# A change to a kernel

A Trainium2 kernel in raw Bass. Each change is traced through the code before it is run; then its result is given, and at the end why.

## The inputs

From the reference program:

~~~python
D_MODEL = 1024
BATCH = 1
SEQ = 512
DEPTH = 1
CHUNK = 64
N_MIXERS = 2
N_GDN_LAYERS = (DEPTH + N_MIXERS - 1) // N_MIXERS
N_SB_LAYERS = DEPTH // N_MIXERS
GDN_HEAD_DIM = 128
GDN_QK_HEADS = D_MODEL // GDN_HEAD_DIM
GDN_V_HEADS = 2 * GDN_QK_HEADS
GDN_KEY_DIM = GDN_QK_HEADS * GDN_HEAD_DIM
GDN_VAL_DIM = GDN_V_HEADS * GDN_HEAD_DIM
GDN_CONV_DIM = 2 * GDN_KEY_DIM + GDN_VAL_DIM
GDN_IN_DIM = GDN_CONV_DIM + GDN_VAL_DIM + 2 * GDN_V_HEADS
CONV_WIDTH = 4
SB_HEAD_DIM = 64
SB_HEADS = D_MODEL // SB_HEAD_DIM
Q_BLOCK = 128
FFN_HIDDEN = -(-(8 * D_MODEL) // (3 * 256)) * 256
EPS = 1e-6
kernel_name = "hybrid_gdn_stickbreaking_trunk"
_drawn_inputs = setup_inputs
def setup_inputs(seed: int = 0) -> dict:
    key = jax.random.key(seed)
    ks = jax.random.split(key, 20)
    nrm = jax.random.normal
    f32 = jnp.float32
    x = nrm(ks[0], (BATCH, SEQ, D_MODEL), f32)
    gdn_w_in = nrm(ks[1], (N_GDN_LAYERS, D_MODEL, GDN_IN_DIM), f32) * D_MODEL ** -0.5
    gdn_conv_w = nrm(ks[2], (N_GDN_LAYERS, GDN_CONV_DIM, CONV_WIDTH), f32) * CONV_WIDTH ** -0.5
    gdn_a_log = jnp.log(jax.random.uniform(ks[3], (N_GDN_LAYERS, GDN_V_HEADS), f32, 1.0, 16.0))
    dt = jnp.exp(jax.random.uniform(ks[4], (N_GDN_LAYERS, GDN_V_HEADS), f32,
                                    math.log(1e-3), math.log(1e-1)))
    gdn_dt_bias = dt + jnp.log(-jnp.expm1(-dt))
    gdn_norm_w = 1.0 + 0.02 * nrm(ks[5], (N_GDN_LAYERS, GDN_HEAD_DIM), f32)
    gdn_w_out = nrm(ks[6], (N_GDN_LAYERS, GDN_VAL_DIM, D_MODEL), f32) * GDN_VAL_DIM ** -0.5
    sb_w_qkv = nrm(ks[7], (N_SB_LAYERS, D_MODEL, 3 * D_MODEL), f32) * D_MODEL ** -0.5
    sb_w_o = nrm(ks[8], (N_SB_LAYERS, D_MODEL, D_MODEL), f32) * D_MODEL ** -0.5
    mix_norm_w = 1.0 + 0.02 * nrm(ks[9], (DEPTH, D_MODEL), f32)
    ffn_norm_w = 1.0 + 0.02 * nrm(ks[10], (DEPTH, D_MODEL), f32)
    ffn_w_gate = nrm(ks[11], (DEPTH, D_MODEL, FFN_HIDDEN), f32) * D_MODEL ** -0.5
    ffn_w_up = nrm(ks[12], (DEPTH, D_MODEL, FFN_HIDDEN), f32) * D_MODEL ** -0.5
    ffn_w_down = nrm(ks[13], (DEPTH, FFN_HIDDEN, D_MODEL), f32) * FFN_HIDDEN ** -0.5
    final_norm_w = 1.0 + 0.02 * nrm(ks[14], (D_MODEL,), f32)
    return {"x": x, "gdn_w_in": gdn_w_in, "gdn_conv_w": gdn_conv_w, "gdn_a_log": gdn_a_log,
            "gdn_dt_bias": gdn_dt_bias, "gdn_norm_w": gdn_norm_w, "gdn_w_out": gdn_w_out,
            "sb_w_qkv": sb_w_qkv, "sb_w_o": sb_w_o, "mix_norm_w": mix_norm_w,
            "ffn_norm_w": ffn_norm_w, "ffn_w_gate": ffn_w_gate, "ffn_w_up": ffn_w_up,
            "ffn_w_down": ffn_w_down, "final_norm_w": final_norm_w}
def setup_inputs(seed=0):
    import zlib
    import numpy as np
    out = dict(_drawn_inputs(seed))
    spreads = {}
    factors = {'gdn_norm_w': 4.45, 'mix_norm_w': 2.993, 'ffn_norm_w': 4.415, 'final_norm_w': 2.871}
    for name, (base, spread) in spreads.items():
        noise = np.random.default_rng([zlib.crc32(name.encode()), seed]).standard_normal(out[name].shape)
        drawn = base * np.exp(spread * noise) if base else spread * noise
        out[name] = __import__('jax').numpy.asarray(drawn.astype(out[name].dtype))
    for name, factor in factors.items():
        out[name] = (out[name] * factor).astype(out[name].dtype)
    return out
~~~

## The kernel

This version passes the check below. Parts that the changes do not touch are left out, as marked.

~~~python
from contextlib import ExitStack
import numpy as np
import concourse.bass as bass
from concourse import mybir
F32 = mybir.dt.float32
F32R = mybir.dt.float32r
ALU = mybir.AluOpType
ACT = mybir.ActivationFunctionType
P = 128
D = 1024
T = 512
NT = T // P
KD = D // P
HEADS = 16
GROUPS = HEADS // 2
CONV = 4
PADC = CONV - 1
FFN = 2816
KF = FFN // P
EPS = 1e-6
CONV_DIM = 4096
VAL = 2048
KO = VAL // P
LEVELS = (1, 2, 3, 4, 5, 6, 7)
IDENT, INCL, STRICT, PAIR = range(4)
LEVEL0 = 4
NCONST = LEVEL0 + len(LEVELS)
K_G, K_GC, K_NEG_EGC, K_DEC, K_EGL, K_BETA = range(6)
HALF = 4
RING = 4
SLOT_K = 6
UNITS_GROUP = 12
U_OUT = GROUPS * UNITS_GROUP
U_FFN = U_OUT + 4 * KD
U_DOWN = U_FFN + 4 * KF
DOWN_K = (6, 6, 5, 5)
Z_SLICES, QKV_SLICES = 16, 32
FILL = {"y0": 3, "y1": 0}
for _l in LEVELS:
    FILL[f"p{_l}"] = 1
    FILL[f"x{_l}"] = 1
FILL["p1"] = 2
FILL.update({"t": 4, "r": 5, "f": 4})
for _t in range(NT):
    FILL[f"z{_t}"] = 1
    FILL[f"s{_t}"] = 1
FILL.update({"kn": 4, "kk": 0, "end": 48})
FILL_LAST = {"y0": 8, "y1": 2}
for _l in LEVELS:
    FILL_LAST[f"p{_l}"] = 2 if _l > 3 else 0
    FILL_LAST[f"x{_l}"] = 2 if _l > 3 else _l // 3
FILL_LAST["p1"] = 6
FILL_LAST.update({"t": 0, "r": 1, "f": 1, "z0": 1, "s0": 1, "z1": 1, "s1": 1, "z2": 1, "s2": 0, "z3": 0, "s3": 0,
                  "kn": 3, "end": 21})
EXTRA_ROUND = {1: ((), ()), 2: ((0,), (0, 1)), 3: ((1,), (2, 3)), 4: ((2,), (4, 5)), 5: ((), (6, 7, 8, 9)),
               6: ((3,), (10, 11)), 7: ((4,), (12, 13))}
V_SILU_LEVEL = 5
NLE_SET = "natural_log_exp_and_others"
def shape_constants():
    i = np.arange(P)
    row, col = i[:, None], i[None, :]
    eye = (row == col).astype(np.float32)
    tabs = [eye, (row <= col).astype(np.float32), (row < col).astype(np.float32),
            eye - ((col == row + 1) & (row % 2 == 0)).astype(np.float32)]
    for lv in LEVELS:
        b = 1 << (lv - 1)
        off = (row // (2 * b) == col // (2 * b)) & ((row // b) % 2 == 1) & ((col // b) % 2 == 0)
        tabs.append(eye - off.astype(np.float32))
    return np.ascontiguousarray(np.stack(tabs, 1).astype(np.float32).reshape(P, NCONST * P))
def build(nc, x, w_in, conv_w, a_log, dt_bias, norm_w, w_out, mix_w, ffn_w, w_gate, w_up, w_down,
          fin_w, consts, out):
    with ExitStack() as ctx:
        def sem(name):
            return ctx.enter_context(nc.semaphore(name))
        place = [nc.sbuf_base + (-nc.sbuf_base) % 32]
        def sb(name, shape, dt=F32, at=None):
            size = 4
            for n in shape[1:]:
                size *= n
            where = place[0] if at is None else at
            if at is None:
                place[0] += -(-size // 32) * 32
            return nc.alloc_sbuf_tensor_at(name, shape, dt, offset=where)
        cst = sb("cst", [P, NCONST, P])
# ... lines 85 to 89 left out
        B_ZERO, B_EPS, B_ONE, B_QEPS = range(4)
# ... lines 91 to 110 left out
        x_at = place[0]
# ... lines 112 to 114 left out
        d_at = place[0]
        yr = sb("yr", [P, 2, NT, 2, P], F32R)
        dmat = sb("dmat", [P, 2, NT, P], at=d_at)
        dcmat = sb("dcmat", [P, 2, NT, P])
        p_at = place[0]
        pmat = sb("pmat", [P, 2, NT, P], F32R)
        fmat = sb("fmat", [P, 2, NT, P], F32R, at=p_at)
        qhat = sb("qhat", [P, 2, NT, P])
        attn = sb("attn", [P, 2, NT, P])
        kdec = sb("kdec", [P, 2, NT, P])
        qk, ktok = attn[:, 1, :, :], kdec[:, 1, :, :]
        qsq = sb("qsq", [P, T])
        ksq = sb("ksq", [P, NT, P])
        ksum = sb("ksum", [P, NT])
        rbuf = sb("rbuf", [P, 2, P])
        zbuf = sb("zbuf", [P, 2, P])
        state = sb("state", [P, 2, P])
        gates = sb("gates", [P, 6, HEADS, NT])
        gg = sb("gg", [P, 6, 2, NT])
        cwg = sb("cwg", [P, 4, CONV])
        s1 = sb("s1", [P, NT])
        rc = sb("rc", [P, NT])
        nk = sb("nk", [P, NT])
        cc = sb("cc", [P, 2, NT])
        cd = sb("cd", [P, 2, NT])
        ost_at = place[0]
        ost = sb("ost", [P, HEADS, T])
        xt_at = place[0]
        xt = sb("xt", [P, KD, T])
        assert place[0] <= nc.sbuf_usable_end, place[0]
        xs = sb("xs", [P, NT, D], at=work)
        xn = sb("xn", [P, NT, D], at=work + 16384)
        ss = sb("ss", [P, NT], at=work + 32768)
# ... lines 148 to 151 left out
        ba_hi = sb("ba_hi", [P, KD, P], F32R)
        ba_lo = sb("ba_lo", [P, KD, P], F32R)
        bat = sb("bat", [P, T])
        vrow = sb("vrow", [3 * KD + 1, P])
        alog = sb("alog", [P, HEADS])
        dtb = sb("dtb", [P, HEADS])
        ealog = sb("ealog", [P, HEADS])
        bt = sb("bt", [P, NT, HEADS])
        yt = sb("yt", [P, NT, HEADS])
        ab = sb("ab", [P, NT, HEADS])
        sp_ = sb("sp_", [P, NT, HEADS])
        gl_gc = sb("gl_gc", [P, HEADS * NT])
        o_hi = sb("o_hi", [P, KO, T], F32R, at=base)
        o_lo = sb("o_lo", [P, KO, T], F32R, at=ost_at)
        place[0] = base
        act_lo = sb("act_lo", [P, KF, T], F32R)
        h2_at = place[0]
        h2_hi = sb("h2_hi", [P, KD, T], F32R)
        h2_lo = sb("h2_lo", [P, KD, T], F32R)
        sq = sb("sq", [P, 4, T], at=place[0])
        act_hi = sb("act_hi", [P, KF, T], F32R)
        tmp = sb("tmp", [P, 2, T])
        rstd2 = sb("rstd2", [P, T])
        rstd3 = sb("rstd3", [P, NT])
        assert place[0] <= xt_at and base + 32768 <= h2_at
        yw = sb("yw", [P, 2, T], at=h2_at)
        ytok = sb("ytok", [P, NT, D], at=h2_at + 16384)
        bank = [ctx.enter_context(nc.psum_tensor(f"bank{i}", [P, T], F32)) for i in range(8)]
        b4 = [b[:, :].rearrange("p (t i) -> p t i", i=P) for b in bank]
        ident = cst[:, IDENT, :]
        def over_tiles(table):
            return cst[:, table, :].unsqueeze(1).to_broadcast([P, NT, P])
        def per_token(col, n=NT):
            return col.unsqueeze(2).to_broadcast([P, n, P])
# ... lines 186 to 210 left out
        vec_done = sem("vec_done")
        xt_in_bank = sem("xt_in_bank")
        xt_copied = sem("xt_copied")
        h_in_bank = sem("h_in_bank")
        h_hi_ready = sem("h_hi_ready")
        h_lo_ready = sem("h_lo_ready")
        ba_in_bank = sem("ba_in_bank")
        bat_copied = sem("bat_copied")
        ba_turned = sem("ba_turned")
        gate_act = sem("gate_act")
        gate_dve = sem("gate_dve")
        sums_in_bank = sem("sums_in_bank")
        bc_done = sem("bc_done")
        kk_done = sem("kk_done")
        kt_done = sem("kt_done")
        vt_done = sem("vt_done")
        p_done = sem("p_done")
        yr_done = sem("yr_done")
        xt_done = sem("xt_done")
        res_done = sem("res_done")
        yf_done = sem("yf_done")
        ks_done = sem("ks_done")
        z_done = sem("z_done")
        o_done = sem("o_done")
        sn_done = sem("sn_done")
# ... lines 236 to 303 left out
        yt_copied = sem("yt_copied")
        y_done = [sem(f"y_done{t}") for t in range(NT)]
        win = w_in.rearrange("(k p) n -> p k n", p=P)
        wov = w_out.rearrange("(k p) n -> p k n", p=P)
        wgv = w_gate.rearrange("(k p) n -> p k n", p=P)
        wuv = w_up.rearrange("(k p) n -> p k n", p=P)
        wdv = w_down.rearrange("(k p) n -> p k n", p=P)
        cwv = conv_w.rearrange("(n p) j -> p n j", p=P)
        nl = len(LEVELS)
        OUT_BANK = (6, 7, 0, 1, 6, 7, 6, 7)
        def out_source(p):
            if p < 12:
                tile, q = p // 3, p % 3
            elif p < 16:
                tile, q = p - 12, 3
            else:
                tile, q = p // 4, p % 4
            return tile, wout_raw[tile % 4][:, HALF * q:HALF * q + HALF, :], 16 * (tile // 4 + 1)
        def slices_before(fill, step):
            n = 0
            for name in fill:
                n += fill[name]
                if name == step:
                    break
            return n
        block = ctx.enter_context(nc.Block())
        @block.sync
        def _(sp):
            for t in range(NT):
                sp.dma_start(xs[:, t, :], x[t * P:(t + 1) * P, :]).then_inc(x_in[t], 16)
            sp.dma_start(ident, consts[:, IDENT * P:(IDENT + 1) * P]).then_inc(ident_in, 16)
            sp.dma_start(ba_raw[:, :, :], win[:, :, CONV_DIM + VAL + 32 - P:CONV_DIM + VAL + 32]).then_inc(ba_in, 16)
            def load_group(g, reuse):
                c = g * P
                if reuse:
                    sp.wait_ge(lo_ready, g * UNITS_GROUP - 8)
                sp.dma_start(wraw[0][:, :, 0:P], win[:, :, bass.ds(c, P)]).then_inc(w1_in[0], 16)
                sp.dma_start(wraw[0][:, :, P:2 * P], win[:, :, bass.ds(c + D, P)]).then_inc(w1_in[0], 16)
                if reuse:
                    sp.wait_ge(lo_ready, g * UNITS_GROUP - 4)
                sp.dma_start(wraw[1][:, :, :], win[:, :, bass.ds(c * 2 + 2 * D, 2 * P)]).then_inc(w1_in[1], 16)
                if reuse:
                    sp.wait_ge(lo_ready, g * UNITS_GROUP)
                sp.dma_start(wraw[2][:, :, :], win[:, :, bass.ds(c * 2 + CONV_DIM, 2 * P)]).then_inc(w1_in[2], 16)
            load_group(0, False)
            with sp.Fori(1, GROUPS) as g:
# ... lines 350 to 354 left out
            for c in range(4, KD):
                sp.wait_ge(lo_ready, U_OUT + 12 + (c - 3))
                sp.dma_start(wout_raw[c - 4][:, :, :], wov[:, :, c * P:(c + 1) * P]).then_inc(wo_in[c - 4], 16)
            def load_pair(j, half, gate_free, up_free):
                sp.wait_ge(lo_ready, gate_free)
                sp.dma_start(wraw[2 * half][:, :, :], wgv[:, :, bass.ds(j * 2 * P, 2 * P)]).then_inc(wf_in[2 * half], 16)
                sp.wait_ge(lo_ready, up_free)
                sp.dma_start(wraw[2 * half + 1][:, :, :], wuv[:, :, bass.ds(j * 2 * P, 2 * P)]).then_inc(wf_in[2 * half + 1], 16)
            load_pair(0, 0, U_OUT + 20, U_OUT + 24)
            load_pair(1, 1, U_OUT + 28, U_OUT + 32)
# ... lines 365 to 372 left out
            with sp.Fori(1, KD // 2) as i:
                for s in range(2):
                    sp.wait_ge(lo_ready, i * 8 + (U_DOWN - 8 + 4 * (s + 1)))
                    sp.dma_start(wdown_raw[s][:, :, :], wdv[:, :, bass.ds(i * 2 * P + s * P, P)]).then_inc(wd_in[s], 16)
            for t in range(NT):
                sp.wait_ge(y_done[t], 2)
# ... lines 379 to 381 left out
        def _(pool):
# ... lines 383 to 386 left out
            nc.gpsimd.tensor_tensor(ba_lo[:, :, :], ba_raw[:, :, :], ba_hi[:, :, :].bitcast(F32),
                                    ALU.subtract).then_inc(ba_ready, 1)
            def lo(n, slot, src):
                pool.wait_ge(hi_ready, n + 1)
                nc.gpsimd.tensor_tensor(wlo[slot][:, 0:src.shape[1], :], src, whi[slot][:, 0:src.shape[1], :].bitcast(F32),
                                        ALU.subtract).then_inc(lo_ready, 1)
            def group(g, first):
                for u in range(6):
# ... lines 395 to 403 left out
                            pool.wait_ge(units_used, n - (RING - 1))
                        if not first:
                            pool.sem_inc(slot_free, 1)
                        nc.gpsimd.tensor_copy(whi[m % RING][:, 0:HALF, :], src).then_inc(hi_ready, 1)
                        lo(n, m % RING, src)
            group(0, True)
            with pool.Fori(1, GROUPS) as g:
                group(g, False)
            def o_lo_of(k):
                pool.wait_ge(o_hi_ready, k + 1)
                nc.gpsimd.tensor_tensor(o_lo[:, k, :], ost[:, k, :], o_hi[:, k, :].bitcast(F32),
                                        ALU.subtract).then_inc(o_lo_ready, 1)
            heads_at = {0: range(0, 4), 1: range(4, 8), 2: range(8, 12), 5: range(12, 14), 11: range(14, 16)}
            for p in range(4 * KD):
                lo(U_OUT + p, p % RING, out_source(p)[1])
                for k in heads_at.get(p, ()):
                    o_lo_of(k)
            def pair(n0, half):
                for m in range(8):
                    up, f, hf = (m // 2) % 2, m // 4, m % 2
                    lo(n0 + m, m % RING, wraw[2 * half + up][:, HALF * hf:HALF * hf + HALF, f * P:(f + 1) * P])
            with pool.Fori(0, 5) as i:
                pair(i * 16 + U_FFN, 0)
                pair(i * 16 + (U_FFN + 8), 1)
            pair(U_FFN + 80, 0)
# ... lines 429 to 434 left out
        def _(pe):
            pe.wait_ge(ident_in, 16)
            pe.wait_ge(vec_in, 64)
            nv = 3 * KD + 1
            nc.tensor.transpose(bank[7][:, 0:nv], vrow[:, :], cst[0:nv, IDENT, 0:nv]).then_inc(vec_in_bank, 1)
            pe.wait_ge(xn_ready, NT)
            for k in range(KD):
# ... lines 442 to 454 left out
            def yr_bank(a, t):
                return bank[2 + 2 * a + t // 2][:, :].rearrange("p (t k i) -> p t k i", k=2, i=P)[:, t % 2, :, :]
            def unit(dst, slot, kk, rhs_hi, rhs_lo, k0, first, last):
                for k in range(kk):
                    for n, (w, r) in enumerate(((wlo, rhs_hi), (whi, rhs_lo), (whi, rhs_hi))):
                        mm = nc.tensor.matmul(dst, w[slot][:, k, :], r[:, k0 + k, :],
                                              start=(first and k == 0 and n == 0),
                                              stop=(last and k == kk - 1 and n == 2))
                mm.then_inc(units_used, 1)
            def project(g, n, start=False):
                u, k, m = n // KD, n % KD, n // HALF
                if k == 0:
                    if u < 2 and not start:
                        pe.wait_ge(zsilu_done, g * 2 - (1 - u))
                    elif u == 1:
                        pe.wait_ge(bat_copied, 1)
                    elif u >= 2:
                        pe.wait_ge(evac_done, g * 4 + (u - 1))
                if k % HALF == 0:
                    pe.wait_ge(lo_ready, g * UNITS_GROUP + (m + 1))
                for j, (w, r) in enumerate(((wlo, h_hi), (whi, h_lo), (whi, h_hi))):
                    mm = nc.tensor.matmul(bank[6 + u % 2][:, :], w[m % RING][:, k % HALF, :], r[:, k, :],
                                          start=(k == 0 and j == 0), stop=(k == KD - 1 and j == 2))
                if k % HALF == HALF - 1:
                    mm.then_inc(units_used, 1)
            def out_slice(m):
                p = m // HALF
                tile, q = p // 3, p % 3
                k = HALF * q + m % HALF
                if m % HALF == 0:
                    pe.wait_ge(lo_ready, U_OUT + p + 1)
                if tile == 0:
                    pe.wait_ge(o_lo_ready, k + 1)
                for j, (w, r) in enumerate(((wlo, o_hi), (whi, o_lo), (whi, o_hi))):
                    mm = nc.tensor.matmul(bank[OUT_BANK[tile]][:, :], w[p % RING][:, m % HALF, :], r[:, k, :],
                                          start=(k == 0 and j == 0), stop=False)
                if m % HALF == HALF - 1:
                    mm.then_inc(units_used, 1)
            for n in range(KD):
                project(0, n, True)
            pe.wait_ge(bat_copied, 1)
            for t in range(NT):
                mm = nc.tensor.transpose(b4[4][:, t, :], bat[:, t * P:(t + 1) * P], ident)
            mm.then_inc(ba_turned, 1)
            for k in range(KD):
                pe.wait_ge(x_in[k % NT], 16)
                if k >= 4:
                    pe.wait_ge(xt_copied, k - 3)
                for t in range(NT):
                    mm = nc.tensor.transpose(b4[k % 4][:, t, :], xs[:, t, k * P:(k + 1) * P], ident)
                mm.then_inc(xt_in_bank, 1)
                if k >= 2:
                    project(0, KD + k - 2, True)
            for n in range(KD + 6, 2 * KD):
                project(0, n, True)
            pe.wait_ge(ones_set, 1)
            pe.wait_ge(const_in, 16)
            pe.wait_ge(gate_dve, 6)
            gall = gates[:, K_G, :, :].rearrange("p h t -> p (h t)")
            nc.tensor.matmul(bank[5][:, 0:HEADS * NT], cst[:, INCL, :], gall, start=True, stop=True)
            nc.tensor.matmul(bank[5][:, HEADS * NT:2 * HEADS * NT], ones[:, :], gall,
                             start=True, stop=True).then_inc(sums_in_bank, 1)
            def gc_rows(g):
                pe.wait_ge(gg_done, g + 1)
                for a in range(2):
                    for t in range(NT):
                        mm = nc.tensor.matmul(b4[a][:, t, :], gg[:, K_G, a, t:t + 1].to_broadcast([P, P]),
                                              cst[:, INCL, :], start=True, stop=True)
                    mm.then_inc(bc_done, 1)
            def turn_keys(g):
                pe.wait_ge(silu_done, g * 2 + 1)
                for t in range(NT):
                    mm = nc.tensor.transpose(b4[3][:, t, :], kq[:, t, 0, :], ident)
                mm.then_inc(kt_done, 1)
            def key_products(g):
                pe.wait_ge(silu_done, g * 2 + 2)
                pe.wait_ge(egrow_done, g * 2 + 2)
                for t in range(NT):
                    mm = nc.tensor.matmul(bank[t // 2][:, (t % 2) * 256:(t % 2) * 256 + 256],
                                          kq[:, t, 0, :], kq[:, t, :, :].rearrange("p a i -> p (a i)"),
                                          start=True, stop=True)
                mm.then_inc(kk_done, 1)
            for n in range(2 * KD, 3 * KD):
                project(0, n)
            gc_rows(0)
            for n in range(3 * KD, QKV_SLICES):
                project(0, n)
            turn_keys(0)
            key_products(0)
            def delta_rule(g, last):
                plan = FILL_LAST if last else FILL
                issued = [0]
                def fill(step):
                    for _ in range(plan[step]):
                        n = issued[0]
                        if n < Z_SLICES:
                            project(g, QKV_SLICES + n)
                        elif last and n < Z_SLICES + 48:
                            out_slice(n - Z_SLICES)
                        elif n < Z_SLICES + QKV_SLICES:
                            project(g + 1, n - Z_SLICES)
                        issued[0] += 1
# ... lines 557 to 668 left out
            def square_sum(c):
                pe.wait_ge(x1sq_done, c + 1)
                nc.tensor.matmul(bank[5][:, :], ones[:, :], sq[:, c % 4, :],
                                 start=(c == 0), stop=(c == KD - 1)).then_inc(x1ss_done, 1)
# ... lines 673 to 687 left out
            def ffn_tile(n0, up, f, par, free, first_pass=False):
                if free:
                    pe.wait_ge(prod_done if up else gs_done, f - 1)
                for hf in range(2):
                    pe.wait_ge(lo_ready, n0 + (hf + 1))
                    if first_pass and hf == 1:
                        pe.wait_ge(h2_lo_ready, KD)
                    elif first_pass:
                        pe.wait_ge(h2_lo_ready, KD // 2)
                    unit(bank[2 * up + par][:, :], 2 * up + hf, HALF, h2_hi, h2_lo, HALF * hf, hf == 0, hf == 1)
            def ffn_pair(n0, f0, free):
                for f in range(2):
                    for up in range(2):
                        ffn_tile(n0 + (4 * f + 2 * up), up, f0 + f, f, free)
# ... lines 702 to 715 left out
            def down_tile(n0, c, s, free, first=False):
                if free:
                    pe.wait_ge(x2_done, c - 1)
                k0 = 0
                for q in range(4):
                    pe.wait_ge(lo_ready, n0 + (q + 1))
                    if first:
                        pe.wait_ge(act_lo_ready, k0 + DOWN_K[q])
                    unit(bank[6 + s][:, :], q, DOWN_K[q], act_hi, act_lo, k0, q == 0, q == 3)
                    k0 += DOWN_K[q]
            def finish_tile(c, s):
                pe.wait_ge(x2sq_done, c + 1)
                for t in range(NT):
                    mm = nc.tensor.matmul(bank[5][:, t:t + 1], tmp[:, s, t * P:(t + 1) * P], ones[:, 0:1],
                                          start=False, stop=False, skip_group_check=True)
                mm.then_inc(x2ss_done, 1)
                pe.wait_ge(yw_done, c + 1)
                for t in range(NT):
                    dst = bank[t][:, (c % 4) * P:(c % 4 + 1) * P]
                    mm = nc.tensor.transpose(dst, yw[:, s, t * P:(t + 1) * P], ident)
                mm.then_inc(yt_in_bank, 1)
# ... lines 737 to 746 left out
        def _(act):
            for n, vec in enumerate((mix_w, ffn_w, fin_w)):
                act.dma_start(vrow[n * KD:(n + 1) * KD, :], vec.rearrange("(k p) -> k p", p=P)).then_inc(vec_in, 16)
            act.dma_start(vrow[3 * KD:3 * KD + 1, :], norm_w.unsqueeze(0)).then_inc(vec_in, 16)
            act.dma_start(alog[:, :], a_log.unsqueeze(0).to_broadcast([P, HEADS])).then_inc(small_in, 16)
            act.dma_start(dtb[:, :], dt_bias.unsqueeze(0).to_broadcast([P, HEADS])).then_inc(small_in, 16)
            for u, first in enumerate((0, KD)):
                act.dma_start(cw[:, :, u, :], cwv[:, first:first + KD, :]).then_inc(small_in, 16)
            for u in range(2):
                act.dma_start(cw[:, :, 2 + u, :],
                              cwv[:, 2 * KD:4 * KD, :].rearrange("p (g u) j -> p g u j", u=2)[:, :, u, :]
                              ).then_inc(small_in, 16)
            act.dma_start(cst[:, 1:, :].rearrange("p a b -> p (a b)"), consts[:, P:]).then_inc(const_in, 16)
            act.preload_act_table_set(NLE_SET)
            for t in range(NT):
# ... lines 762 to 768 left out
            act.wait_ge(vec_in_bank, 1)
            nc.scalar.copy(vcol[:, :], bank[7][:, 0:3 * KD + 1]).then_inc(vec_done, 1)
            act.wait_ge(ba_in, 16)
            nc.scalar.copy(ba_hi[:, :, :], ba_raw[:, :, :]).then_inc(ba_hi_ready, 1)
            act.wait_ge(vec_done, 1)
            for k in range(KD):
# ... lines 775 to 778 left out
            act.wait_ge(ba_in_bank, 1)
            nc.scalar.copy(bat[:, :], bank[7][:, :]).then_inc(bat_copied, 1)
            act.wait_ge(ba_turned, 1)
            nc.scalar.activation(bt[:, :, :], b4[4][:, :, P - 32:P - 16], ACT.Exp, scale=-1.0).then_inc(gate_act, 1)
            act.wait_ge(gate_dve, 2)
            nc.scalar.activation(ab[:, :, :], ab[:, :, :], ACT.Exp, scale=-1.0).then_inc(gate_act, 1)
            act.wait_ge(gate_act, 3)
            nc.scalar.activation(ab[:, :, :], ab[:, :, :], ACT.Ln, bias=biases[:, B_ONE:B_ONE + 1]).then_inc(gate_act, 1)
            for k in range(KD):
                act.wait_ge(xt_in_bank, k + 1)
                nc.scalar.copy(xt[:, k, :], bank[k % 4][:, :]).then_inc(xt_copied, 1)
            def evac(g, u):
                act.wait_ge(units_used, g * UNITS_GROUP + 2 * (u + 1))
                nc.scalar.copy(raw[:, u, PADC:PADC + T], bank[6 + u % 2][:, :]).then_inc(evac_done, 1)
            act.wait_ge(sums_in_bank, 1)
            flat = [gates[:, k, :, :].rearrange("p h t -> p (h t)") for k in range(6)]
            nc.scalar.activation(flat[K_NEG_EGC], bank[5][:, 0:HEADS * NT], ACT.Exp).then_inc(gate_act, 1)
            nc.scalar.activation(flat[K_EGL], bank[5][:, HEADS * NT:2 * HEADS * NT], ACT.Exp).then_inc(gate_act, 1)
            act.wait_ge(gate_dve, 9)
            nc.scalar.activation(flat[K_DEC], gl_gc[:, :], ACT.Exp).then_inc(gate_act, 1)
            act.wait_ge(pad_set, 1)
            evac(0, 0)
            evac(0, 1)
            def silu_kq(g):
                for n in range(2):
                    act.wait_ge(conv_done, g * 2 + n + 1)
                    nc.scalar.activation(kq[:, :, n, :], dcmat[:, n, :, :], ACT.Silu).then_inc(silu_done, 1)
            def take_keys(g):
                act.wait_ge(kt_done, g + 1)
                nc.scalar.copy(ktok[:, :, :], b4[3][:, :, :]).then_inc(ktok_copied, 1)
                for t in range(NT):
                    nc.scalar.activation(ksq[:, t, :], b4[3][:, t, :], ACT.Square, accum_out=ksum[:, t:t + 1]).then_inc(ksq_done, 1)
            def square_q(g):
                act.wait_ge(silu_done, g * 2 + 2)
                nc.scalar.activation(qsq[:, :].rearrange("p (t i) -> p t i", i=P), kq[:, :, 1, :],
                                     ACT.Square).then_inc(sq_done, 1)
            def decay(g):
                for a in range(2):
                    act.wait_ge(arg_done, g * 2 + a + 1)
                    nc.scalar.activation(qhat[:, a, :, :], b4[a][:, :, :], ACT.Exp).then_inc(egrow_done, 1)
                for a in range(2):
                    nc.scalar.activation(dmat[:, a, :, :], dmat[:, a, :, :], ACT.Exp).then_inc(dexp_done, 1)
            def key_length(g):
                act.wait_ge(s1_done, g + 1)
                nc.scalar.activation(nk[:, :], s1[:, :], ACT.Ln).then_inc(nkln_done, 1)
                act.wait_ge(nkln_done, g + 1)
                nc.scalar.activation(nk[:, :], nk[:, :], ACT.Exp, scale=0.5).then_inc(nk_done, 1)
            def take_kq(g):
                act.wait_ge(kk_done, g + 1)
                for hf in range(2):
                    pairs = bank[hf][:, :].rearrange("p (t a i) -> p t a i", a=2, i=P)
                    act.wait_ge(a_chain, g * 4 + 4)
                    nc.scalar.copy(qk[:, 2 * hf:2 * hf + 2, :], pairs[:, :, 1, :]).then_inc(qk_copied, 1)
            evac(0, 2)
            silu_kq(0)
# ... lines 834 to 840 left out
            def round_unit(n, slot, src, loaded=None, loads=None):
                if loaded is not None:
                    act.wait_ge(loaded, loads)
                act.wait_ge(units_used, n - (RING - 1))
                nc.scalar.copy(whi[slot][:, 0:src.shape[1], :], src).then_inc(hi_ready, 1)
            def round_out(p):
                tile, src, loads = out_source(p)
                round_unit(U_OUT + p, p % RING, src, wo_in[tile % 4], loads)
            def round_o(k):
                act.wait_ge(fin_done, k + 1)
                nc.scalar.copy(o_hi[:, k, :], ost[:, k, :]).then_inc(o_hi_ready, 1)
            def delta_rule(g, last):
                plan = FILL_LAST if last else FILL
                taken = [0]
                def evac_before(step):
                    done = min(slices_before(plan, step), Z_SLICES if last else 48) // KD
                    while taken[0] < done:
                        u = taken[0]
                        if u < 2:
                            if last:
                                act.wait_ge(fin_done, g * 2)
                            act.wait_ge(units_used, g * UNITS_GROUP + 2 * (u + 5))
                            nc.scalar.activation(sz[:, u, :], bank[6 + u][:, :], ACT.Silu).then_inc(zsilu_done, 1)
                        else:
                            evac(g + 1, u - 2)
                        taken[0] += 1
                for a in range(2):
                    act.wait_ge(a_done, g * 2 + a + 1)
                    nc.scalar.copy(yr[:, a, :, 1, :], amat[:, a, :, :]).then_inc(ar_done, 1)
                for i, lv in enumerate(LEVELS):
                    evac_before(f"p{lv}")
# ... lines 872 to 882 left out
                    lo_half, hi_half = (1 if i == 0 else 0), (1 if i == nl - 1 else 2)
                    for a in range(2):
                        act.wait_ge(yr_done, g * (2 * nl) + 2 * i + a + 1)
                        for hf in range(2):
                            pair = bank[2 + 2 * a + hf][:, :].rearrange("p (t k i) -> p t k i", k=2, i=P)
                            op = nc.scalar.copy(yr[:, a, 2 * hf:2 * hf + 2, lo_half:hi_half, :],
                                                pair[:, :, lo_half:hi_half, :])
                        op.then_inc(yr_copied, 1)
                evac_before("t")
                for a in range(2):
                    act.wait_ge(xt_done, g * 2 + a + 1)
                    nc.scalar.copy(xmat[:, a, :, :], b4[a][:, :, :]).then_inc(x_copied, 1)
                if last:
                    round_out(5)
                evac_before("f")
                for t in range(NT):
                    evac_before(f"z{t}")
                    act.wait_ge(z_done, g * NT + t + 1)
                    nc.scalar.copy(zbuf[:, :, :].rearrange("p a i -> p (a i)"), bank[1][:, 0:2 * P]).then_inc(z_copied, 1)
                    if last and t < 3:
                        round_out(6 + t)
                if not last:
                    silu_kq(g + 1)
                act.preload_act_table_set(NLE_SET)
                if not last:
                    take_keys(g + 1)
# ... lines 909 to 937 left out
            for p in range(11, 16):
                round_out(p)
            def round_ffn(n0, half, m, first=False, loads=None):
                up, f, hf = (m // 2) % 2, m // 4, m % 2
                need = loads if m in (0, 2) else None
                round_unit(n0 + m, m % RING, wraw[2 * half + up][:, HALF * hf:HALF * hf + HALF, f * P:(f + 1) * P],
                           wf_in[2 * half + up] if need is not None else None, need)
            def take_x1(c):
                act.wait_ge(x1_done, c + 1)
                if c >= 4:
                    act.wait_ge(x1ss_done, c - 3)
                nc.scalar.activation(sq[:, c % 4, :], xt[:, c, :], ACT.Square).then_inc(x1sq_done, 1)
                nc.scalar.activation(h2_hi[:, c, :], xt[:, c, :], ACT.Copy, scale=ffnw[:, c:c + 1]).then_inc(h2_hi_ready, 1)
# ... lines 951 to 963 left out
            nc.scalar.activation(rstd2[:, :], rstd2[:, :], ACT.Exp, scale=-0.5).then_inc(rstd2_done, 1)
            def ffn_pair(f0, n0, half, loads, next_loads):
                for f in range(2):
                    for q in range(4):
# ... lines 968 to 976 left out
                    act.wait_ge(prod2_done, f0 + (f + 1))
                    nc.scalar.copy(act_hi[:, bass.ds(f0 + f, 1), :].squeeze(1), tmp[:, f, :]).then_inc(act_hi_ready, 1)
            def round_down(c, s, q):
                k = sum(DOWN_K[:q])
                round_unit(U_DOWN + 4 * c + q, q, wdown_raw[s][:, k:k + DOWN_K[q], :],
                           wd_in[s] if q == 0 else None, 16 * (c // 2 + 1))
# ... lines 983 to 986 left out
            def take_x2(c):
                act.wait_ge(x2_done, c + 1)
                if c >= 2:
                    act.wait_ge(x2ss_done, c - 1)
                    act.wait_ge(yt_in_bank, c - 1)
                else:
                    act.wait_ge(act_lo_ready, KF)
                nc.scalar.activation(tmp[:, c % 2, :], xt[:, c, :], ACT.Square).then_inc(x2sq_done, 1)
                nc.scalar.activation(yw[:, c % 2, :], xt[:, c, :], ACT.Copy, scale=finw[:, c:c + 1]).then_inc(yw_done, 1)
            for c in range(KD):
# ... lines 997 to 999 left out
                if c == 4:
                    act.wait_ge(yt_in_bank, 4)
                    for t in range(NT):
                        nc.scalar.copy(ytok[:, t, 0:T], bank[t][:, :]).then_inc(yt_copied, 1)
                take_x2(c)
            act.preload_act_table_set(NLE_SET)
# ... lines 1006 to 1014 left out
        def _(dve):
# ... lines 1016 to 1019 left out
            for k in range(KD):
                dve.wait_ge(h_hi_ready, k + 1)
                nc.vector.scalar_tensor_tensor(out=h_lo[:, k, :], in0=bank[k % 4][:, :], scalar=mixw[:, k:k + 1],
                                               in1=h_hi[:, k, :].bitcast(F32), op0=ALU.mult,
                                               op1=ALU.subtract).then_inc(h_lo_ready, 1)
            dve.wait_ge(small_in, 96)
            dve.wait_ge(gate_act, 2)
            nc.vector.tensor_tensor(yt[:, :, :], b4[4][:, :, P - 16:P], dtb[:, :].unsqueeze(1).to_broadcast([P, NT, HEADS]),
                                    ALU.add).then_inc(gate_dve, 1)
            dve.wait_ge(gate_dve, 1)
            nc.vector.scalar_tensor_tensor(out=ab[:, :, :], in0=yt[:, :, :], scalar=-1.0, in1=yt[:, :, :],
                                           op0=ALU.mult, op1=ALU.max).then_inc(gate_dve, 1)
            nc.vector.tensor_scalar(bt[:, :, :], bt[:, :, :], 1.0, None, ALU.add).then_inc(gate_dve, 1)
            dve.wait_ge(gate_dve, 3)
            by_head = [gates[:, k, :, :].rearrange("p h t -> p t h") for k in range(6)]
# ... lines 1035 to 1037 left out
            nc.vector.scalar_tensor_tensor(out=sp_[:, :, :], in0=yt[:, :, :], scalar=0.0, in1=ab[:, :, :],
                                           op0=ALU.max, op1=ALU.add).then_inc(gate_dve, 1)
            dve.wait_ge(gate_dve, 5)
            nc.vector.scalar_tensor_tensor(out=by_head[K_G], in0=sp_[:, :, :], scalar=-1.0,
                                           in1=ealog[:, :].unsqueeze(1).to_broadcast([P, NT, HEADS]),
                                           op0=ALU.mult, op1=ALU.mult).then_inc(gate_dve, 1)
            dve.wait_ge(gate_act, 6)
            nc.vector.tensor_copy(flat[K_GC], bank[5][:, 0:HEADS * NT]).then_inc(gate_dve, 1)
            nc.vector.tensor_scalar(flat[K_NEG_EGC], flat[K_NEG_EGC], -1.0, None, ALU.mult).then_inc(gate_dve, 1)
            dve.wait_ge(gate_dve, 7)
            nc.vector.tensor_tensor(gl_gc[:, :], bank[5][:, HEADS * NT:2 * HEADS * NT], flat[K_GC],
                                    ALU.subtract).then_inc(gate_dve, 1)
            dve.wait_ge(gate_act, 7)
            dve.wait_ge(xt_copied, KD)
            nc.vector.memset(raw[:, :, 0:PADC], 0.0).then_inc(pad_set, 1)
            dve.wait_ge(gate_dve, 9)
            def take_taps(g):
                nc.vector.tensor_copy(cwg[:, :, :], cw[:, bass.ds(g, 1), :, :].squeeze(1)).then_inc(cwg_done, 1)
                dve.wait_ge(cwg_done, g + 1)
            def take_scalars(g):
                nc.vector.tensor_copy(gg[:, :, :, :], gates[:, :, bass.ds(g * 2, 2), :]).then_inc(gg_done, 1)
                dve.wait_ge(gg_done, g + 1)
            def convolve(g, j, n, tiles, accs, step, done):
                u, acc = tiles[n], accs[n]
                src = raw[:, u, j:j + T].rearrange("p (t i) -> p t i", i=P)
                if j == CONV - 1:
                    dve.wait_ge(evac_done, g * 4 + (u + 1))
                    nc.vector.tensor_scalar(acc, src, cwg[:, u, j:j + 1], None, ALU.mult).then_inc(step, 1)
                else:
                    dve.wait_ge(step, g * 6 + 2 * (CONV - 2 - j) + n + 1)
                    nc.vector.scalar_tensor_tensor(out=acc, in0=src, scalar=cwg[:, u, j:j + 1], in1=acc,
                                                   op0=ALU.mult, op1=ALU.add).then_inc(done if j == 0 else step, 1)
            kq_acc = (dcmat[:, 0, :, :], dcmat[:, 1, :, :])
            v_acc = tuple(va[:, a, :].rearrange("p (t i) -> p t i", i=P) for a in range(2))
            def convolve_kq(g, j, n):
                convolve(g, j, n, (1, 0), kq_acc, conv_step, conv_done)
            def convolve_v(g, j):
                for n in range(2):
                    convolve(g, j, n, (2, 3), v_acc, vconv_step, vconv_done)
            def exponents(g):
                for a in range(2):
                    dve.wait_ge(bc_done, g * 2 + a + 1)
                    for t in range(NT):
                        op = nc.vector.tensor_scalar(dmat[:, a, t, :], b4[a][:, t, :], gg[:, K_GC, a, t:t + 1], 0.0,
                                                     ALU.subtract, ALU.min)
                    op.then_inc(arg_done, 1)
            def column_factors(g):
                dve.wait_ge(ksq_done, g * 4 + 4)
                nc.vector.tensor_scalar(s1[:, :], ksum[:, :], EPS, None, ALU.add).then_inc(s1_done, 1)
                dve.wait_ge(s1_done, g + 1)
                nc.vector.reciprocal(rc[:, :], s1[:, :]).then_inc(c_chain, 1)
                dve.wait_ge(c_chain, g * 3 + 1)
                nc.vector.tensor_tensor(cc[:, :, :], gg[:, K_BETA, :, :], rc[:, :].unsqueeze(1).to_broadcast([P, 2, NT]),
                                        ALU.mult).then_inc(c_chain, 1)
                dve.wait_ge(c_chain, g * 3 + 2)
                nc.vector.tensor_tensor(cd[:, :, :], cc[:, :, :], gg[:, K_DEC, :, :], ALU.mult).then_inc(c_chain, 1)
            def decay_times_c(g):
                dve.wait_ge(silu_done, g * 2 + 2)
                for a in range(2):
                    dve.wait_ge(dexp_done, g * 2 + a + 1)
                    for t in range(NT):
                        nc.vector.scalar_tensor_tensor(out=dcmat[:, a, t, :], in0=dmat[:, a, t, :], scalar=cc[:, a, t:t + 1],
                                                       in1=cst[:, STRICT, :], op0=ALU.mult, op1=ALU.mult).then_inc(dc_done, 1)
            def unit_plus_n(g):
                dve.wait_ge(kk_done, g + 1)
                for a in range(2):
                    dve.wait_ge(dc_done, g * 8 + 4 * a + 4)
                    for hf in range(2):
                        pairs = bank[hf][:, :].rearrange("p (t a i) -> p t a i", a=2, i=P)
                        nc.vector.tensor_tensor(amat[:, a, 2 * hf:2 * hf + 2, :], pairs[:, :, 0, :],
                                                dcmat[:, a, 2 * hf:2 * hf + 2, :], ALU.mult).then_inc(a_chain, 1)
                for a in range(2):
                    dve.wait_ge(a_chain, g * 4 + 2 * a + 2)
                    nc.vector.tensor_tensor(amat[:, a, :, :], amat[:, a, :, :], over_tiles(IDENT), ALU.add).then_inc(a_done, 1)
            take_taps(0)
            take_scalars(0)
# ... lines 1114 to 1119 left out
            unit_plus_n(0)
            def delta_rule(g, last):
                convolve_v(g, 3)
                def between_levels(i):
# ... lines 1124 to 1141 left out
                for i, lv in enumerate(LEVELS):
                    for a in range(2):
                        dve.wait_ge(p_done, g * (2 * nl) + 2 * i + a + 1)
                        if i > 0:
                            dve.wait_ge(yr_done, g * (2 * nl) + 2 * (i - 1) + a + 1)
                        nc.vector.tensor_tensor(pmat[:, a, :, :], b4[a][:, :, :], over_tiles(LEVEL0 + i), ALU.mult).then_inc(pm_done, 1)
                    between_levels(i)
                dve.wait_ge(a_chain, g * 4 + 4)
                for a in range(2):
                    for t in range(NT):
                        nc.vector.scalar_tensor_tensor(out=dcmat[:, a, t, :], in0=ident, scalar=cc[:, a, t:t + 1],
                                                       in1=dcmat[:, a, t, :], op0=ALU.mult,
                                                       op1=ALU.add).then_inc(dg_done, 1)
                dve.wait_ge(qk_copied, g * 2 + 2)
                for a in range(2):
# ... lines 1157 to 1252 left out
INPUTS = ("x", "gdn_w_in", "gdn_conv_w", "gdn_a_log", "gdn_dt_bias", "gdn_norm_w", "gdn_w_out",
          "mix_norm_w", "ffn_norm_w", "ffn_w_gate", "ffn_w_up", "ffn_w_down")
def kernel(**inputs):
    import concourse.bacc as bacc
    from concourse.bass_utils import run_bass_kernel_spmd
    nc = bacc.Bacc("TRN2", target_bir_lowering=False, num_devices=1)
    arrays = {name: np.ascontiguousarray(np.asarray(inputs[name])[0]) for name in INPUTS}
    arrays["final_norm_w"] = np.ascontiguousarray(inputs["final_norm_w"])
    arrays["shape_constants"] = shape_constants()
    args = [nc.dram_tensor(f"in_{name}", a.shape, F32, kind="ExternalInput").ap() for name, a in arrays.items()]
    result = nc.dram_tensor("result", (T, D), F32, kind="ExternalOutput").ap()
    build(nc, *args, result)
    r = run_bass_kernel_spmd(nc, [{f"in_{name}": a for name, a in arrays.items()}], core_ids=[0])
    return r.results[0]["result"].reshape(1, T, D)
~~~

## The check

Each version is built for the chip and then run in the instruction-level simulator with its race detector on. The run must end, and the outputs must be finite and agree with the reference within bounds. A version can fail by a data race, a semaphore race, a deadlock, NaN or inf, wrong values, a read of memory that it has not written, or a refusal by the build. The simulator fills memory that was never written with NaN and refuses most reads of bytes that still belong to an earlier tile.

## Change 1, to the kernel above

~~~diff
--- before.py
+++ after.py
@@ -45,15 +45,11 @@
     FILL[f"z{_t}"] = 1
     FILL[f"s{_t}"] = 1
 FILL.update({"kn": 4, "kk": 0, "end": 48})
-FILL_LAST = {"y0": 8, "y1": 2}
-for _l in LEVELS:
-    FILL_LAST[f"p{_l}"] = 2 if _l > 3 else 0
-    FILL_LAST[f"x{_l}"] = 2 if _l > 3 else _l // 3
-FILL_LAST["p1"] = 6
-FILL_LAST.update({"t": 0, "r": 1, "f": 1, "z0": 1, "s0": 1, "z1": 1, "s1": 1, "z2": 1, "s2": 0, "z3": 0, "s3": 0,
-                  "kn": 3, "end": 21})
-EXTRA_ROUND = {1: ((), ()), 2: ((0,), (0, 1)), 3: ((1,), (2, 3)), 4: ((2,), (4, 5)), 5: ((), (6, 7, 8, 9)),
-               6: ((3,), (10, 11)), 7: ((4,), (12, 13))}
+FILL_LAST = {"y0": 6, "y1": 1, "p1": 3, "x1": 2, "p2": 2, "x2": 2, "p3": 0, "x3": 0, "p4": 0, "x4": 2, "p5": 2,
+             "x5": 2, "p6": 2, "x6": 2, "p7": 2, "x7": 1, "t": 2, "r": 3, "f": 1, "z0": 1, "s0": 1, "z1": 1,
+             "s1": 1, "z2": 1, "s2": 0, "z3": 0, "s3": 0, "kn": 3, "end": 21}
+EXTRA_ROUND = {1: ((), ()), 2: ((), ()), 3: ((0, 1), (0, 1)), 4: ((2,), (2, 3, 4)), 5: ((3,), (5, 6, 7)),
+               6: ((4,), (8, 9, 10)), 7: ((5,), (11, 12, 13))}
 V_SILU_LEVEL = 5
 NLE_SET = "natural_log_exp_and_others"
 def shape_constants():
@@ -124,7 +120,7 @@
         kdec = sb("kdec", [P, 2, NT, P])
         qk, ktok = attn[:, 1, :, :], kdec[:, 1, :, :]
         qsq = sb("qsq", [P, T])
-        ksq = sb("ksq", [P, NT, P])
+        ksq = sb("ksq", [P, NT, P], at=x_at)
         ksum = sb("ksum", [P, NT])
         rbuf = sb("rbuf", [P, 2, P])
         zbuf = sb("zbuf", [P, 2, P])
@@ -132,6 +128,9 @@
         gates = sb("gates", [P, 6, HEADS, NT])
         gg = sb("gg", [P, 6, 2, NT])
         cwg = sb("cwg", [P, 4, CONV])
+        gc_parts = sb("gc_parts", [P, P], F32R)
+        pick = sb("pick", [P, HEADS * NT], F32R)
+        pickg = sb("pickg", [P, 2, NT], F32R)
         s1 = sb("s1", [P, NT])
         rc = sb("rc", [P, NT])
         nk = sb("nk", [P, NT])
@@ -161,6 +160,8 @@
         ab = sb("ab", [P, NT, HEADS])
         sp_ = sb("sp_", [P, NT, HEADS])
         gl_gc = sb("gl_gc", [P, HEADS * NT])
+        gc_twice = sb("gc_twice", [P, 2, HEADS * NT])
+        gc_first = sb("gc_first", [P, P], F32R)
         o_hi = sb("o_hi", [P, KO, T], F32R, at=base)
         o_lo = sb("o_lo", [P, KO, T], F32R, at=ost_at)
         place[0] = base
@@ -220,6 +221,11 @@
         gate_act = sem("gate_act")
         gate_dve = sem("gate_dve")
         sums_in_bank = sem("sums_in_bank")
+        gc_twice_made = sem("gc_twice_made")
+        gc_turned = sem("gc_turned")
+        gc_first_made = sem("gc_first_made")
+        gc_parts_made = sem("gc_parts_made")
+        pick_made = sem("pick_made")
         bc_done = sem("bc_done")
         kk_done = sem("kk_done")
         kt_done = sem("kt_done")
@@ -313,7 +319,7 @@
         OUT_BANK = (6, 7, 0, 1, 6, 7, 6, 7)
         def out_source(p):
             if p < 12:
-                tile, q = p // 3, p % 3
+                tile, q = 2 * (p // 6) + p % 2, p % 6 // 2
             elif p < 16:
                 tile, q = p - 12, 3
             else:
@@ -413,7 +419,7 @@
                 pool.wait_ge(o_hi_ready, k + 1)
                 nc.gpsimd.tensor_tensor(o_lo[:, k, :], ost[:, k, :], o_hi[:, k, :].bitcast(F32),
                                         ALU.subtract).then_inc(o_lo_ready, 1)
-            heads_at = {0: range(0, 4), 1: range(4, 8), 2: range(8, 12), 5: range(12, 14), 11: range(14, 16)}
+            heads_at = {1: range(0, 3), 2: range(3, 6), 3: range(6, 9), 4: range(9, 11), 5: range(11, 14), 11: range(14, 16)}
             for p in range(4 * KD):
                 lo(U_OUT + p, p % RING, out_source(p)[1])
                 for k in heads_at.get(p, ()):
@@ -479,7 +485,7 @@
                     mm.then_inc(units_used, 1)
             def out_slice(m):
                 p = m // HALF
-                tile, q = p // 3, p % 3
+                tile, q = 2 * (p // 6) + p % 2, p % 6 // 2
                 k = HALF * q + m % HALF
                 if m % HALF == 0:
                     pe.wait_ge(lo_ready, U_OUT + p + 1)
@@ -518,8 +524,8 @@
                 pe.wait_ge(gg_done, g + 1)
                 for a in range(2):
                     for t in range(NT):
-                        mm = nc.tensor.matmul(b4[a][:, t, :], gg[:, K_G, a, t:t + 1].to_broadcast([P, P]),
-                                              cst[:, INCL, :], start=True, stop=True)
+                        mm = nc.tensor.matmul(b4[a][:, t, :], pickg[:, a, t:t + 1].to_broadcast([P, P]),
+                                              gc_parts[:, :], start=True, stop=True)
                     mm.then_inc(bc_done, 1)
             def turn_keys(g):
                 pe.wait_ge(silu_done, g * 2 + 1)
@@ -534,7 +540,12 @@
                                           kq[:, t, 0, :], kq[:, t, :, :].rearrange("p a i -> p (a i)"),
                                           start=True, stop=True)
                 mm.then_inc(kk_done, 1)
-            for n in range(2 * KD, 3 * KD):
+            for n in range(2 * KD, 2 * KD + 4):
+                project(0, n)
+            pe.wait_ge(gc_twice_made, 2)
+            nc.tensor.transpose(bank[5][:, P:2 * P], gc_twice[:, :, :].rearrange("p k n -> p (k n)"),
+                                ident).then_inc(gc_turned, 1)
+            for n in range(2 * KD + 4, 3 * KD):
                 project(0, n)
             gc_rows(0)
             for n in range(3 * KD, QKV_SLICES):
@@ -796,6 +807,10 @@
             nc.scalar.activation(flat[K_EGL], bank[5][:, HEADS * NT:2 * HEADS * NT], ACT.Exp).then_inc(gate_act, 1)
             act.wait_ge(gate_dve, 9)
             nc.scalar.activation(flat[K_DEC], gl_gc[:, :], ACT.Exp).then_inc(gate_act, 1)
+            act.wait_ge(gc_turned, 1)
+            half = HEADS * NT
+            nc.scalar.copy(gc_parts[0:half, :], bank[5][0:half, P:2 * P]).then_inc(gc_first_made, 1)
+            nc.scalar.copy(gc_first[half:P, :], bank[5][half:P, P:2 * P]).then_inc(gc_first_made, 1)
             act.wait_ge(pad_set, 1)
             evac(0, 0)
             evac(0, 1)
@@ -892,8 +907,6 @@
                 for a in range(2):
                     act.wait_ge(xt_done, g * 2 + a + 1)
                     nc.scalar.copy(xmat[:, a, :, :], b4[a][:, :, :]).then_inc(x_copied, 1)
-                if last:
-                    round_out(5)
                 evac_before("f")
                 for t in range(NT):
                     evac_before(f"z{t}")
@@ -1047,6 +1060,15 @@
             dve.wait_ge(gate_dve, 7)
             nc.vector.tensor_tensor(gl_gc[:, :], bank[5][:, HEADS * NT:2 * HEADS * NT], flat[K_GC],
                                     ALU.subtract).then_inc(gate_dve, 1)
+            for k in range(2):
+                nc.vector.tensor_copy(gc_twice[:, k, :], bank[5][:, 0:HEADS * NT]).then_inc(gc_twice_made, 1)
+            dve.wait_ge(gc_first_made, 2)
+            half = HEADS * NT
+            nc.vector.tensor_tensor(gc_parts[half:P, :], bank[5][half:P, P:2 * P], gc_first[half:P, :].bitcast(F32),
+                                    ALU.subtract).then_inc(gc_parts_made, 1)
+            nc.vector.tensor_tensor(pick[:, :], ident[:, 0:half], ident[:, half:P], ALU.add).then_inc(pick_made, 1)
+            dve.wait_ge(gc_parts_made, 1)
+            dve.wait_ge(pick_made, 1)
             dve.wait_ge(gate_act, 7)
             dve.wait_ge(xt_copied, KD)
             nc.vector.memset(raw[:, :, 0:PADC], 0.0).then_inc(pad_set, 1)
@@ -1055,6 +1077,8 @@
                 nc.vector.tensor_copy(cwg[:, :, :], cw[:, bass.ds(g, 1), :, :].squeeze(1)).then_inc(cwg_done, 1)
                 dve.wait_ge(cwg_done, g + 1)
             def take_scalars(g):
+                nc.vector.tensor_copy(pickg[:, :, :].rearrange("p a t -> p (a t)"),
+                                      pick[:, bass.ds(g * 2 * NT, 2 * NT)])
                 nc.vector.tensor_copy(gg[:, :, :, :], gates[:, :, bass.ds(g * 2, 2), :]).then_inc(gg_done, 1)
                 dve.wait_ge(gg_done, g + 1)
             def convolve(g, j, n, tiles, accs, step, done):
~~~

### Trace

1. Hunks in order.
   - `FILL_LAST` and `EXTRA_ROUND` get new schedules for the last group.
   - `ksq` moves to `x_at`.
   - New SBUF: `gc_parts`, `pick`, `pickg` in the main region; `gc_twice`, `gc_first` in the setup region.
   - New semaphores: `gc_twice_made`, `gc_turned`, `gc_first_made`, `gc_parts_made`, `pick_made`.
   - `out_source` and `out_slice` interleave tiles 0/1 and then 2/3 for p < 12; `heads_at` changes.
   - `gc_rows` multiplies `pickg` by `gc_parts` instead of `gg` by the `INCL` table.
   - PE: `project(0, 16..19)`, wait on `gc_twice_made`, transpose into `bank[5][:, P:2*P]` raising `gc_turned`, then `project(0, 20..23)`.
   - ACT: wait on `gc_turned` and two copies, placed before `pad_set` and `evac(0, 0)`.
   - ACT: `round_out(5)` after `xt_done` goes.
   - DVE: `gc_twice` copies, wait on `gc_first_made`, subtract, `pick`, two waits, all before the `raw` pad memset. `take_scalars` also copies `pickg`.

2. Fill totals. New counts: y0..p1 give 10, x1 12, p2 14, x2 16, p3/x3/p4 still 16, x4 18, p5..x6 26, p7 28, x7 29, t 31, r 34, f 35, z0..z2 40, kn 43, end 64. The old table: 10 after y1, 16 after p1, 17 after x3, 33 after x7, 33 after t, 34 after r, 35 after f, 40 after z2, 43, 64. Both end at 64 = 16 + 48, so all z and out slices are issued.

3. Rounding list. New first tuples give round_out 0..5 over levels 3..7, and `round_out(5)` at the end of the levels is removed, so unit 5 is still rounded once. The second tuples still give 0..13. The loop that consumes them is left out, so its inner order is not judged.

4. Interleaved units. p = 0..5 gives (tile, q) = (0,0),(1,0),(0,1),(1,1),(0,2),(1,2); p = 6..11 gives the same with tiles 2 and 3. `out_source` and `out_slice` agree. Could tile 1 read an `o_lo` head that is not ready? Unit 1 (tile 1, q 0) follows unit 0, which waited `o_lo_ready` up to 4, and the same holds for q 1 and 2. Tiles 2/3 use banks 0 and 1; their first slice is m = 24, n = 40, reached only after `z2`, as before. Consistent.

5. Arithmetic of the new rows. `gc_twice` holds GC twice along the free axis, so its transpose has row r = GC column r % 64. Rows 0..63 of `gc_parts` are the rounded value, rows 64..127 the remainder. `pick` has a 1 in row r at column r % 64. `pickg` takes columns g*8..g*8+7, matching `(h t)` with h = 2g + a. A product column is hi + lo = the cumulative sum at token i, which is what the `INCL` product gave.

6. Operand legality. `gc_first[half:P]`, `bank[5][half:P]` and `gc_parts[half:P]` all start at partition 64. The subtract has one PSUM input, within the Trainium skill's PSUM rule of one for VectorE. `pick` reads `ident` twice from the same start partition. F32R outputs are written by engine ops, as `h_lo` is. `ident` is loaded before `sums_in_bank`, since PE waited `ident_in`, and DVE reached this point through `gate_act` 6.

7. Bank 5 overlap. Does the transpose meet an ACT or DVE access of bank 5? ACT's two exponentials are `gate_act` 5 and 6; DVE waits for 6 before its reads; PE waits `gc_twice_made` 2, behind the last DVE read in the FIFO. ACT then reads after `gc_turned`, DVE after `gc_first_made` 2. The accesses take turns.

8. Placement. `ksq` leaves 2048 bytes and the three new tiles take 512 + 256 + 32 = 800, so `xt_at` falls by 1248. The assertion `place[0] <= xt_at` needs lines 91 to 110, which are left out, so the margin cannot be formed. What lies at `x_at` is also left out (lines 112 to 114).

9. Waits around the transpose. The question: can PE reach it? PE's order is `project(0, 16)`, 17, 18, 19, then `pe.wait_ge(gc_twice_made, 2)`, then the transpose that raises `gc_turned`.
   For n = 16: u = 16 // 8 = 2, k = 0. `start` is False, `u < 2` is false, `u == 1` is false, so `elif u >= 2: pe.wait_ge(evac_done, g * 4 + (u - 1))` is `evac_done >= 1`.
   `evac_done` is raised by `evac`, whose ACT copy is `nc.scalar.copy(raw[:, u, PADC:PADC + T], bank[6 + u % 2][:, :]).then_inc(evac_done, 1)`. The first call is `evac(0, 0)`.

10. ACT's order after `sums_in_bank`: two exponentials, wait `gate_dve` 9, `K_DEC` exponential (`gate_act` 7), then `act.wait_ge(gc_turned, 1)`, the two copies, `act.wait_ge(pad_set, 1)`, and only then `evac(0, 0)`.
   `evac` is defined immediately ahead of these printed lines, so no earlier call of it exists. At this point `evac_done` = 0.
   `gc_turned` is raised only by the transpose, which PE issues after `project(0, 16)`. PE waits for `evac_done` 1; ACT waits for `gc_turned` 1. Each stands ahead of the other's increment in its own instruction stream.

11. Can another engine break this? DVE makes `gc_twice_made` 2 and then stops at `dve.wait_ge(gc_first_made, 2)`, raised by ACT's copies behind the `gc_turned` wait. So `pad_set` also stays 0, a second hold on `evac(0, 0)`. GpSimd and SP only feed `lo_ready` and the weight slots. Before the change ACT went straight from `K_DEC` to `pad_set` and `evac(0, 0)`, and the DVE memset needed only `gate_act` 7 and `xt_copied`, with no dependence on a PE step after `project(0, 16)`.

12. Earlier PE steps: `project(0, 0..15)` use start=True and wait only `bat_copied` and `lo_ready`; the sums matmuls follow `gate_dve` 6. They complete, so the machine does reach the cycle. GpSimd's ring: 4 slots, and PE consumed units 0..3, so unit 4 is ready and does not matter.

13. Remaining: the `pickg` copy has no increment of its own, and PE's `gc_rows` relies on the `gg_done` increment of the next DVE op in the FIFO. That is a smaller doubt, lying beyond the stop. The space assertion and the `ksq` alias rest on unseen lines. The cycle PE (`evac_done >= 1`) → ACT (`gc_turned >= 1`) → PE holds on every schedule and comes before any of the reworked output schedule runs. The forecast is a deadlock in the setup of group 0.

Verdict before the run: it deadlocks (chance of passing: 3 in 100).

### Result

The version deadlocked.

~~~text
DeadlockException: Deadlock detected!
simulate(): machine quiescent with 17 timeline(s) still parked — deadlock:
  core 0 I-342: parked on SemWait { wait: SyncWait { sync_type: semaphore, id: 127, ant_name: Some("units_used"), wait_mode: sem_ge_imm, wait_value: Some(5), wait_reg: None }, receive_overhead_ns: 35 }
  core 0 I-3560: parked on SemWait { wait: SyncWait { sync_type: semaphore, id: 150, ant_name: Some("gc_turned"), wait_mode: sem_ge_imm, wait_value: Some(1), wait_reg: None }, receive_overhead_ns: 8 }
  core 0 I-4362: parked on SemWait { wait: SyncWait { sync_type: semaphore, id: 151, ant_name: Some("gc_first_made"), wait_mode: sem_ge_imm, wait_value: Some(2), wait_reg: None }, receive_overhead_ns: 7 }
[cut]
~~~

## Trying a fix

Steps 9 to 11 found it: `I-3560` is ACT's `gc_turned` wait and `I-4362` DVE's `gc_first_made` wait. `I-342`, `units_used` 5, fits a ring wait for unit 4 (n = 8, 8 - 3). The transpose must precede `project(0, 16)`, which needs `evac_done` 1.

~~~diff
--- before.py
+++ after.py
@@ -541,10 +541,8 @@
                                           start=True, stop=True)
                 mm.then_inc(kk_done, 1)
-            for n in range(2 * KD, 2 * KD + 4):
-                project(0, n)
             pe.wait_ge(gc_twice_made, 2)
             nc.tensor.transpose(bank[5][:, P:2 * P], gc_twice[:, :, :].rearrange("p k n -> p (k n)"),
                                 ident).then_inc(gc_turned, 1)
-            for n in range(2 * KD + 4, 3 * KD):
+            for n in range(2 * KD, 3 * KD):
                 project(0, n)
             gc_rows(0)
~~~

The transpose then waits only for DVE's two `gc_twice` copies, which need `sums_in_bank` and `gate_act` 6, both upstream of any `evac`. `gc_turned` frees ACT, then `gc_first_made` frees DVE, then `pad_set` frees `evac(0, 0)`. Slices 16 to 23 keep their order and bank 5 still changes hands by waits. What may remain hidden is the `ksq` alias at `x_at`, the new output schedule, or the unincremented `pickg` copy; these weigh moderately. Chance of passing: 77 in 100.

The patched version passed the check.

The pass confirms the cure: the cycle is gone and none of the possible hidden faults that the forecast names trips the check. It was not run on a chip. "The transpose must precede `project(0, 16)`" is too strong: ACT's `gc_turned` wait and copies could follow `evac(0, 0)`, if DVE's pad memset preceded its `gc_first_made` wait. That holds for the waits alone: whether `raw` shares bytes with `gc_twice` or `gc_first` rests on left-out lines.

## Why change 1 failed

The rule comes from the code: each engine's stream stops at its wait, so two waits whose increments each lie behind the other can never be met. The semaphore values fix this on any schedule, so a chip would hang too (not run).

Before the change, ACT's way to `evac(0, 0)` asked nothing of PE beyond steps that stand ahead of `project(0, 16)`, and DVE's pad memset waited for no later PE step.

The trace in hindsight. Steps 9 to 11 decided it, and they hold. PE's `evac_done` wait is not among the printed lines of the message; it follows from the code, and the patched run bears it out. Step 12's four consumed units agree with the parked wait for 5, since unit 8 takes the slot of unit 4. The total of 64 and the 1248-byte saving recount correctly.

Step 3 left the consumer loop of `EXTRA_ROUND` unjudged. Step 8 left open the space margin and the `ksq` alias at `x_at`, both on left-out lines. The patched version keeps all of these unchanged, and the check accepts them there. It also keeps the `pickg` copy without an increment of its own, the doubt of step 13; the next DVE copy still carries `gg_done`.

To carry over. When a change adds a round trip between engines to a setup sequence, list each engine's waits ahead of its increment. Here the new ACT wait stood before the first `evac`, while PE needed that `evac` before it could reach the transpose.
